# Two transformer layers: four attention kinds, top-k selection, squared-ReLU feed-forward

A Trainium2 kernel in raw Bass, and a series of changes to it. Each change is traced through the code, then its result is given.

Each layer projects the input, turns the queries and keys of each head into stacked tiles, runs 16 heads of kinds C, A, B and D as 20 jobs, and ends with an output projection, a layer norm and a squared-ReLU feed-forward part. SP moves head data into three slots of `stacks` and weight slabs into `wraw`; Pool sets the rows of ones and splits each slab into a high and a low part, with ACT making the high part of some slabs. For each job PE first computes scores in pieces, from which DVE takes row maxima in `largest`. It then computes transposed scores step by step in `score_t`, ACT exponentiates them, and `pv` accumulates the values in two PSUM banks. The pieces of each job after the first are spread over steps of the job before it. Counting semaphores such as `st_ready`, `s_ready`, `s_max`, `ones_set` and `stacked` order the engines, and DVE also waits on its own `chain` count.

## The inputs

The reference program's inputs, by name, type and shape:

~~~text
x: float32 [1, 1024, 1024]
w_in: float32 [2, 1024, 2596]
rel_bias: float32 [2, 4, 257]
sinks: float32 [2, 4]
diff_lambda: float32 [2, 4, 32]
diff_subln_g: float32 [2, 64]
w_out: float32 [2, 1024, 1024]
ln_g: float32 [2, 2, 1024]
ln_b: float32 [2, 2, 1024]
w_up: float32 [2, 1024, 4096]
w_down: float32 [2, 4096, 1024]
~~~

## The kernel

This version passes the check below. Parts that the changes do not touch are left out, as marked.

~~~python
from contextlib import ExitStack
import numpy as np
import concourse.bass as bass
from concourse import mybir
F32 = mybir.dt.float32
F32R = mybir.dt.float32r
BF16 = mybir.dt.bfloat16
I32 = mybir.dt.int32
U8 = mybir.dt.uint8
ALU = mybir.AluOpType
ACT = mybir.ActivationFunctionType
AX_X = mybir.AxisListType.X
D_MODEL, SEQ, DEPTH, CHUNK, HD = 1024, 1024, 2, 64, 64
P = 128
TILES = SEQ // P
KT = D_MODEL // P
H = 4
D_FF = 4 * D_MODEL
BAND_A, REL_CLIP = 9, 128
TOPK = 256
H_IDX, D_IDX = 4, 32
DQK_C = 32
LN_EPS = 1e-5
ALPHA = (2 * DEPTH) ** 0.25
BIG = 1e30
W = 512
BLK = 256
A_Q, A_K, A_V = 0, 256, 512
B_Q, B_K, B_V = 768, 1024, 1152
C_Q, C_K, C_V = 1280, 1536, 1792
D_Q, D_K, D_V = 2048, 2304, 2368
I_Q, P_IN = 2432, 2596
N_ABC, N_D, N_I = D_Q, I_Q - D_Q, P_IN - I_Q
GROUPS = [(I_Q, P_IN), (D_Q, I_Q)] + [(W * j, W * j + W) for j in (2, 3, 1, 0)]
RING = 4
RAW_RING = 3
V_ROW = H * (HD + 1)
BAND_T = 5
A_W = BAND_T * P
B_W = 2 * P
FF_CHUNKS = D_FF // W
FIRST_SEL = TOPK // P
SEL = list(range(FIRST_SEL, TILES))
SEL_N = [P * (i + 1) for i in SEL]
SEL_AT = [sum(SEL_N[:j]) for j in range(len(SEL))]
NSEL = len(SEL)
BY_DVE, BY_ACT = [4, 3, 1], [5, 2, 0]
COL = {j: c for c, j in enumerate(BY_DVE + BY_ACT)}
TAKE_AFTER = {10: 2, 23: 3}
PARTS = [(0, None), (1, 0), (1, 1)] + [(g, None) for g in range(2, len(GROUPS))]
SLAB_OUT = KT * len(PARTS)
SLAB_UP0 = SLAB_OUT + 2 * 2 * KT
LAST = FF_CHUNKS - 1
N_SLABS = SLAB_UP0 + 2 * KT + 2 * KT * LAST + 2 * KT
BY_SCALAR = list(range(KT + RING, 3 * KT)) + list(range(SLAB_OUT + RING, SLAB_UP0)) + list(range(N_SLABS - 2 * KT, N_SLABS))
def slab_up(c):
    return SLAB_UP0 if c == 0 else SLAB_UP0 + 2 * KT * c
def hidden_place(n):
    c, b = divmod(n, 8)
    half, f = divmod(b, 4) if c == 0 else (b % 2, b // 2)
    return c, f, half
def down_place(n):
    c, b = divmod(n, 16)
    if c < LAST:
        return c, b // 8, b % 8, b % 8
    half, col, t = b // 8, b // 4 % 2, b % 4
    return c, col, 4 * half + t, 4 * col + t
def slab_down(c):
    return SLAB_UP0 + 2 * KT * (c + 1) + (KT if c < LAST else 0)
def turn_bank(n):
    return 2 * (n % 4) + 1 if n >= 40 else n % 4
# ... lines 72 to 96 left out
RELEASE = _plan_releases()
HEADS = [(kind, h) for kind in "CABD" for h in range(H)]
DV = HD
JOBS = [(hd, m) for hd in range(len(HEADS)) for m in range(2 if HEADS[hd][0] == "C" else 1)]
C_JOBS = 2 * H
SCALE = {"A": HD ** -0.5, "B": HD ** -0.5, "C": DQK_C ** -0.5, "D": HD ** -0.5}
SLOT = [0, 1, 0, 1] + [2, 0, 1] * 4
STACK_DMAS = {"C": 12, "A": 6, "B": 6, "D": 6}
STACK_SLAB = SLAB_OUT + RING
def slot_before(hd):
    return max([g for g in range(hd) if SLOT[g] == SLOT[hd]], default=None)
def stacked_count(hd):
    return 16 * sum(STACK_DMAS[HEADS[g][0]] for g in range(hd + 1) if SLOT[g] == SLOT[hd])
def far_queries(kind, kt):
    return min(TILES, kt + {"A": BAND_T, "B": 2}.get(kind, TILES))
def key_order(kind, half):
    if kind == "B":
        return (0, 2, 1, 3) if half == 0 else (4, 6, 3, 5, 7)
    if kind == "A" and half:
        return (4, 0, 1, 2, 3, 5, 6, 7)
    return range(4 * half + 4)
def _steps():
    for job, (hd, _) in enumerate(JOBS):
        kind = HEADS[hd][0]
        for half in range(2):
            keys = key_order(kind, half)
            for at, kt in enumerate(keys):
                yield (job, kt, max(kt, 4 * half), min(far_queries(kind, kt), 4 * half + 4), half,
                       at == 0, at == len(keys) - 1)
STEPS = list(_steps())
N_STEPS = len(STEPS)
FIRST_STEP = [min(n for n, z in enumerate(STEPS) if z[0] == j) for j in range(len(JOBS))] + [N_STEPS]
HALF_END = [n for n, z in enumerate(STEPS) if z[6]]
HALF_OF = {n: m for m, n in enumerate(HALF_END)}
LAG, TURN_LAG = 2, 5
LAST_STEPS = TURN_LAG + 1
def first_key(kind, i):
    return {"A": max(0, i - BAND_T + 1), "B": max(0, i - 1)}.get(kind, 0)
def pieces(job):
    kind = HEADS[JOBS[job][0]][0]
    for i in range(TILES):
        k0 = first_key(kind, i)
        cut = max(k0, i - 1) if kind == "A" else min(i + 1, k0 + 4)
        if k0 < cut:
            yield i, 0, k0, cut
        if cut <= i:
            yield i, 1 if k0 < cut else 0, cut, i + 1
PIECES = [list(pieces(j)) for j in range(len(JOBS))]
PIECE_BASE = [sum(len(z) for z in PIECES[:j]) for j in range(len(JOBS) + 1)]
def at_step(n):
    if n >= N_STEPS:
        return len(JOBS) - 1, n - FIRST_STEP[-2], N_STEPS - FIRST_STEP[-2]
    j = STEPS[n][0]
    return j, n - FIRST_STEP[j], FIRST_STEP[j + 1] - FIRST_STEP[j]
def pieces_at(n):
    j, g, total = at_step(n)
    if j + 1 >= len(JOBS) or g >= total:
        return []
    span, count = -(-total * 5 // 8), len(PIECES[j + 1])
    return [p for p in range(count) if p * span // count == g]
def max_turn_at(n):
    j, g, total = at_step(n)
    return j + 1 < len(JOBS) and g == -(-total * 5 // 8) + 1
PAIR_JOB = {1: 1}
for _p in range(2, len(HEADS) // 2):
    PAIR_JOB[_p] = max(j for j, z in enumerate(JOBS) if z[0] == 2 * _p - 2)
def pair_turn_at(n):
    j, g, _ = at_step(n)
    for p, job in PAIR_JOB.items():
        if job == j and 1 <= g <= 4:
            return p, g - 1
    return None
def build(nc, x_in, w_in, bias_in, sinks_in, lam_in, subln_in, w_out, ln_g, ln_b, w_up, w_down,
          ident_in, cs64_in, cs32_in, bmask_in, lam0_in, selc_in, bias_t_in, resid, out):
    with ExitStack() as ctx:
# ... lines 172 to 177 left out
        S = {n: ctx.enter_context(nc.semaphore(n)) for n in sem_names}
        w_loaded = [ctx.enter_context(nc.semaphore(f"w_loaded{j}")) for j in range(RAW_RING)]
        stacked = [ctx.enter_context(nc.semaphore(f"stacked{j}")) for j in range(3)]
        const_loaded = ctx.enter_context(nc.semaphore("const_loaded"))
        x_first = [ctx.enter_context(nc.semaphore(f"x_first{t}")) for t in range(TILES)]
        at = [nc.sbuf_base]
        def region(n):
            at[0] = -(-at[0] // 32) * 32
            at[0] += n
            return at[0] - n
        def tensor(name, shape, dtype, offset=None):
            size = int(np.prod(shape[1:])) * mybir.dt.size(dtype)
            return nc.alloc_sbuf_tensor_at(name, [P] + list(shape[1:]), dtype,
                                           offset=region(size) if offset is None else offset)
# ... lines 192 to 242 left out
        hidden = [tensor(f"hidden{j}", [P, W], F32, V0 + 4 * W * j) for j in range(4)]
        assert score_bytes + 16 * SEQ <= 4 * SEQ * TILES + 512
        stacks = [[tensor(f"stack{s_}{j}", [P, SEQ], F32R, place + 4 * SEQ * j) for j in range(4)]
                  for s_, place in enumerate((X0 + score_bytes, V0, place[5]))]
        late1 = tensor("late1", [P, SEQ], F32, place[7])
        late2 = tensor("late2", [P, SEQ], F32, place[7] + 4 * SEQ)
        free_d = R1 + 3 * blk_bytes
        junk = [tensor("junk", [P, SEQ], F32, free_d), late1]
        turn1 = tensor("turn1", [P, W], F32, free_d + 8 * W)
        turn2 = tensor("turn2", [P, W], F32, free_d + 12 * W)
        squares = tensor("squares", [P, 4, BLK], F32, free_d + 8 * W)
        other = tensor("other", [P, 4, HD], F32, R1 + 8 * H * P)
        bias_raw = tensor("bias_raw", [P, H, 2 * P], F32, R1)
        bias_hi = tensor("bias_hi", [P, H, 2 * P], F32R, R1 + blk_bytes)
        bias_lo = tensor("bias_lo", [P, H, 2 * P], F32R, R1 + blk_bytes + 8 * H * P)
        selmask = tensor("selmask", [P, 2 * sum(SEL_N)], BF16, X0)
        signs = tensor("signs", [P, 2, SEQ], BF16, X0 + score_bytes + 8 * SEQ)
        const_raw = tensor("const_raw", [P, 5 * P], F32, V0)
# ... lines 261 to 302 left out
        ps = ctx.enter_context(nc.psum_tensor("ps", [P, 8, W], F32))
        def block(c0, n, t0=0, nt=TILES):
            return raw[c0 // BLK][:, t0:t0 + nt, c0 % BLK:c0 % BLK + n]
        first = ctx.enter_context(ExitStack())
        blk = first.enter_context(nc.Block())
        @blk.sync
        def _(sp):
            sp.dma_start(const_raw[:, 0:P], ident_in).then_inc(const_loaded, 16)
            sp.dma_start(const_raw[:, P:5 * P], bmask_in).then_inc(const_loaded, 16)
            sp.dma_start(cs64[:], cs64_in).then_inc(const_loaded, 16)
            sp.dma_start(cs32[:], cs32_in).then_inc(const_loaded, 16)
            sp.dma_start(selc[:], selc_in).then_inc(const_loaded, 16)
            for t in range(TILES):
                sp.dma_start(x[:, t, :], x_in[0, P * t:P * t + P, :]).then_inc(x_first[t], 16)
            sp.wait_ge(const_loaded, 80)
        @blk.vector
        def _(dve):
            nc.vector.memset(zero[:], 0.0)
            nc.vector.memset(halves[:].bitcast(F32), 1.0).then_inc(S["chain"], 1)
            dve.wait_ge(S["chain"], 1)
            nc.vector.memset(halves[:, CHUNK:P].bitcast(F32), 0.0)
            dve.wait_ge(const_loaded, 80)
            nc.vector.tensor_copy(ident_r[:], const_raw[:, 0:P])
            nc.vector.tensor_copy(ident_bf[:], const_raw[:, 0:P])
            nc.vector.tensor_copy(bmask[:], const_raw[:, P:3 * P])
            nc.vector.tensor_copy(bmask_t[:], const_raw[:, 3 * P:5 * P])
            nc.vector.memset(minus_big[:].bitcast(F32), -float(2 ** 100)).then_inc(S["chain"], 1)
            dve.wait_ge(S["chain"], 2)
        first.close()
        for s in list(S.values()):
# ... lines 333 to 337 left out
        def of_layer(a):
            n = len(a.shape)
            names = " ".join("abcdef"[:n])
            return a[bass.ds(layer, 1)].rearrange(f"{names} -> ({names[:3]}) {names[4:]}")
# ... lines 342 to 357 left out
        def _(sp):
            for dst, src in ((sinks[:], sinks_in), (subln[:], subln_in), (lam0[:], lam0_in)):
                sp.dma_start(dst, src[bass.ds(layer, 1)].partition_broadcast(P).rearrange("p a b -> p (a b)")
                             ).then_inc(S["misc_loaded"], 16)
            sp.dma_start(lam4[:], lam_in[bass.ds(layer, 1)].partition_broadcast(P).rearrange(
                "p a b c -> p (a b) c")).then_inc(S["misc_loaded"], 16)
            def stack(hd):
                kind, h = HEADS[hd]
                tiles, earlier = stacks[SLOT[hd]], slot_before(hd)
                sp.wait_ge(S["qk_lo"], 4 * (hd // 2 + 1))
                if earlier is not None:
                    sp.wait_ge(S["st_ready"], FIRST_STEP[max(j for j, z in enumerate(JOBS) if z[0] == earlier) + 1])
                elif SLOT[hd] == 2:
                    sp.wait_ge(S["qk_ready"], 8)
                    sp.wait_ge(S["ones_set"], 5)
                r0 = HD * (h % 2)
                if kind == "C":
                    moves = [(tiles[2 * m + side], DQK_C * x, parts[x_part], r0 + DQK_C * m, DQK_C)
                             for m in range(2)
                             for side, parts, order in ((0, q_parts, (0, 1, 0)), (1, k_parts, (0, 0, 1)))
                             for x, x_part in enumerate(order)]
                else:
                    rk = {"A": r0, "B": HD * (h // 2), "D": 0}[kind]
                    moves = [(tiles[0], 0, q_parts[0], r0, HD), (tiles[0], HD, q_parts[1], r0, HD),
                             (tiles[1], 0, k_parts[0], rk, HD), (tiles[1], HD, k_parts[0], rk, HD),
                             (tiles[2], 0, q_parts[0], r0, HD), (tiles[3], 0, k_parts[1], rk, HD)]
                assert len(moves) == STACK_DMAS[kind]
                for dst, to, src, row, n in moves:
                    sp.dma_start(dst[to:to + n, :].bitcast(F32), src[row:row + n, :].bitcast(F32)
                                 ).then_inc(stacked[SLOT[hd]], 16)
            for n in range(N_SLABS):
                if n == STACK_SLAB:
                    for hd in range(len(HEADS)):
                        stack(hd)
                if n >= RAW_RING:
                    sp.wait_ge(S["w_lo"], n - RAW_RING + 1)
                src, k, a, b = slab_source(n)
                sp.dma_start(wraw[n % RAW_RING][:, 0:b - a],
                             src[bass.ds(layer, 1), P * k:P * k + P, a:b].rearrange("a p n -> (a p) n")
                             ).then_inc(w_loaded[n % RAW_RING], 16)
        @blk.gpsimd
        def _(pool):
            def ones_rows():
                pool.wait_ge(S["roped"], 1)
                pool.wait_ge(S["w_lo"], STACK_SLAB)
                for m, (slot, side) in enumerate(((0, 1), (0, 3), (1, 1), (1, 3))):
                    nc.gpsimd.memset(stacks[slot][side][96:97, :].bitcast(F32), 1.0).then_inc(S["ones_set"], 1)
                    pool.wait_ge(S["ones_set"], m + 1)
                pool.wait_ge(S["qk_ready"], 8)
                nc.gpsimd.memset(stacks[2][3][HD:HD + 1, :].bitcast(F32), 1.0).then_inc(S["ones_set"], 1)
                for slot, hd in ((0, 2), (1, 3)):
                    pool.wait_ge(S["ones_set"], 5 + slot)
                    pool.wait_ge(S["st_ready"], FIRST_STEP[2 * hd + 2])
                    nc.gpsimd.memset(stacks[slot][3][HD:HD + 1, :].bitcast(F32), 1.0).then_inc(S["ones_set"], 1)
                pool.wait_ge(S["ones_set"], 7)
            rounded = 0
            for n in range(N_SLABS):
                if n == STACK_SLAB:
                    ones_rows()
                _, _, a, b = slab_source(n)
                j, w, loaded = n % RING, b - a, wraw[n % RAW_RING][:, 0:b - a]
                pool.wait_ge(w_loaded[n % RAW_RING], 16 * (n // RAW_RING + 1))
                if n >= RING:
                    done, value = RELEASE[n - RING]
                    pool.wait_ge(S[done], value)
                if n in BY_SCALAR:
                    pool.wait_ge(S["w_hi_act"], BY_SCALAR.index(n) + 1)
                else:
                    rounded += 1
                    nc.gpsimd.tensor_copy(whi[j][:, 0:w], loaded).then_inc(S["w_hi"], 1)
                    pool.wait_ge(S["w_hi"], rounded)
                nc.gpsimd.tensor_tensor(wlo[j][:, 0:w], loaded, whi[j][:, 0:w].bitcast(F32),
                                        ALU.subtract).then_inc(S["w_lo"], 1)
        @blk.tensor
        def _(pe):
            mm = nc.tensor.matmul
            def turn_stream(cols, base, tiles=range(TILES), before=lambda t: None):
                for t in tiles:
                    for c in range(2):
# ... lines 437 to 446 left out
            def of_x(t, k):
                return x[:, t, P * k:P * k + P]
            def of_mix(t, k):
                return mix[:, k // 2, t, P * (k % 2):P * (k % 2) + P]
            def product(n0, w, hi, lo, bank_free, ready, tiles=range(TILES), bank0=0):
                for k in range(KT):
                    j = (n0 + k) % RING
# ... lines 454 to 468 left out
            def project(part):
                g, half = PARTS[part]
                def free(bank):
# ... lines 472 to 475 left out
                    elif g == 2:
                        pe.wait_ge(S["i_relu"], NSEL * H_IDX)
                    elif g > 2:
                        pe.wait_ge(S["p_out"], 8 * (g - 1) + bank + 1)
# ... lines 480 to 524 left out
            def score(job, p):
                hd, m = JOBS[job]
                kind, h = HEADS[hd]
                i, _, ka, kb = PIECES[job][p]
                s_ = PIECE_BASE[job] + p
                if p == 0 and m == 0:
                    pe.wait_ge(stacked[SLOT[hd]], stacked_count(hd))
                if s_ >= 2:
                    pe.wait_ge(S["s_max"], s_ - 1)
                o = ps[:, s_ % 2, 0:P * (kb - ka)]
                masked = kb == i + 1 and (kind == "C" or (kind == "D" and i < FIRST_SEL))
                at_q, at_k = slice(P * i, P * i + P), slice(P * ka, P * kb)
                tiles = stacks[SLOT[hd]]
                if kind == "C":
                    q, k = tiles[2 * m:2 * m + 2]
                    last = mm(o, q[0:3 * DQK_C, at_q], k[0:3 * DQK_C, at_k], start=True, stop=not masked)
                else:
                    mm(o, tiles[0][:, at_q], tiles[1][:, at_k], start=True, stop=False)
                    last = mm(o, tiles[2][0:HD, at_q], tiles[3][0:HD, at_k], start=False, stop=not masked)
                if masked:
                    n = P * (kb - ka)
                    last = mm(o[:, n - CHUNK:n], first_half[0:1, :], minus_big[0:1, :], start=False, stop=True)
                last.then_inc(S["s_ready"], 1)
            def turn_max(job):
                pe.wait_ge(S["m_ready"], job + 1)
                pe.wait_ge(S["qk_lo"], 4 * (1 + max([0] + [p for p in PAIR_JOB if PAIR_JOB[p] < job])))
                if job:
                    pe.wait_ge(S["m_copied"], job)
                nc.tensor.transpose(ps[0:TILES, 4, 0:P], mr[:, job % 2, :].bitcast(F32), ident).then_inc(S["m_turned"], 1)
            def score_t(n):
                job, kt, a, b, _, _, _ = STEPS[n]
                hd, m = JOBS[job]
                kind, h = HEADS[hd]
                if n == FIRST_STEP[job]:
                    pe.wait_ge(S["m_row"], 16 * (job + 1))
                    pe.wait_ge(S["ones_set"], max(4, min(7, hd + 1)))
                    if kind == "A":
                        pe.wait_ge(S["bias_t_ready"], 1)
                    if kind == "D":
                        pe.wait_ge(S["masks_ready"], NSEL)
                if n >= 2:
                    pe.wait_ge(S["p_done"], n - 1)
                o = ps[:, 2 + n % 2, 0:P * (b - a)]
                at_k, at_q = slice(P * kt, P * kt + P), slice(P * a, P * b)
                tiles = stacks[SLOT[hd]]
                def to(i, c0=0, c1=P):
                    return o[:, P * (i - a) + c0:P * (i - a) + c1]
                if kind == "C":
                    q, k = tiles[2 * m:2 * m + 2]
                    last = mm(o, k[0:97, at_k], q[0:97, at_q], start=True, stop=a > kt)
                else:
                    mm(o, tiles[1][:, at_k], tiles[0][:, at_q], start=True, stop=False)
                    last = mm(o, tiles[3][0:HD + 1, at_k], tiles[2][0:HD + 1, at_q], start=False,
                              stop=kind == "A" and a > kt + 1 and b <= kt + BAND_T - 1)
                if kind == "A":
                    end = min(b, kt + 2)
                    if a < end:
                        near = slice(P * (a - kt), P * (end - kt))
                        mm(o[:, 0:P * (end - a)], ident_r[:], bias_hi[:, h, near], start=False, stop=False)
                        last = mm(o[:, 0:P * (end - a)], ident_r[:], bias_lo[:, h, near], start=False,
                                  stop=b <= kt + BAND_T - 1)
                    if b == kt + BAND_T:
                        last = mm(to(b - 1, CHUNK, P), first_half[0:1, :], minus_big[0:1, :], start=False, stop=True)
                if kind == "B":
                    last = mm(o, ident_bf[:], bmask_t[:, P * (a - kt):P * (b - kt)], start=False, stop=True)
                if kind == "C" and a == kt or kind == "D" and a == kt and kt < FIRST_SEL:
                    last = mm(to(kt, 0, CHUNK), second_half[0:1, :], minus_big[0:1, :], start=False,
                              stop=kind == "C" or b <= FIRST_SEL)
                if kind == "D":
                    for i in range(max(a, FIRST_SEL), b):
                        c = 2 * SEL_AT[i - FIRST_SEL] + P * kt
                        last = mm(to(i), selmask[:, c:c + P], ident_bf[:], start=False, stop=i == b - 1)
                last.then_inc(S["st_ready"], 1)
            def values(kind, h, kt):
                if kind == "D":
                    return raw_d[:, kt, D_V - D_Q:N_D + 1]
                return {"A": v_a, "B": v_b, "C": v_c}[kind][:, kt, h // 2 if kind == "B" else h, :]
            def pv(n):
                job, kt, a, b, half, fresh, end = STEPS[n]
                kind, h = HEADS[JOBS[job][0]]
                turn = 2 * job + half
                pe.wait_ge(S["p_done"], n + 1)
                if turn >= 2:
                    pe.wait_ge(S["o_evac"], turn - 1)
                mm(ps[0:HD + 1, 5 + turn % 2, P * (a - 4 * half):P * (b - 4 * half)], values(kind, h, kt),
                   probT[n % 4][:, 0:P * (b - a)], start=fresh, stop=end).then_inc(S["pv_done"], 1)
            def turn_out(turn):
                pe.wait_ge(S["o_evac"], turn + 1)
                if turn:
                    pe.wait_ge(S["o_out"], turn)
                for t in range(4):
                    last = nc.tensor.transpose(ps[:, 7, 65 * t:65 * t + 65], oe[turn % 2][0:65, P * t:P * t + P],
                                               ident[0:65, 0:65])
                last.then_inc(S["o_turned"], 1)
            pe.wait_ge(S["p_out"], 8 * len(GROUPS))
            pe.wait_ge(S["roped"], 1)
            for j in range(4):
# ... lines 622 to 662 left out
            pe.wait_ge(S["t_lo"], 40)
            def up(c, halves=(0, 1)):
                for k in range(KT):
                    n = slab_up(c) + k + (KT * halves[0] if c == 0 else 0)
# ... lines 667 to 733 left out
        def _(act):
            def split_hi(dst, base, groups=range(16)):
                for n in groups:
                    t, c = divmod(n, 2)
                    act.wait_ge(S["t_ready"], base + n + 1)
                    nc.scalar.activation(dst[:, 4 * c:4 * c + 4, P * t:P * t + P],
                                         ps[:, turn_bank(base + n), :].rearrange("p (j q) -> p j q", j=4),
                                         ACT.Copy).then_inc(S["t_hi"], 1)
            def weights_hi(slabs):
                for n in slabs:
# ... lines 744 to 748 left out
                    nc.scalar.activation(whi[n % RING][:, 0:b - a], wraw[n % RAW_RING][:, 0:b - a], ACT.Copy
                                         ).then_inc(S["w_hi_act"], 1)
            def take_projection(g, tiles=range(TILES)):
                a, b = GROUPS[g]
                for t in tiles:
# ... lines 754 to 790 left out
            for h in range(H_IDX + 1):
                act.wait_ge(S["ik_lo"], 2 if h < H_IDX else 4)
                for j, part in enumerate((0, 1, 0) if h < H_IDX else (0, 0, 1)):
                    dst, src, row = (iq[h], iq_parts[part], D_IDX * h) if h < H_IDX else (ik, ik_parts[part], 0)
                    act.dma_start(dst[D_IDX * j:D_IDX * j + D_IDX, :].bitcast(F32),
                                  src[row:row + D_IDX, :].bitcast(F32)).then_inc(S["i_stacked"], 16)
            weights_hi(range(2 * KT + RING, 3 * KT))
            take_projection(1, range(4, TILES))
# ... lines 799 to 824 left out
            def take_turn(p, j):
                act.wait_ge(S["qk_ready"], 4 * p + j + 1)
                if j == 0 and p >= 1:
                    for hd in (2 * p - 2, 2 * p - 1):
                        act.wait_ge(stacked[SLOT[hd]], stacked_count(hd))
                dst = (q_parts if j < 2 else k_parts)[0][:, W * (j % 2):W * (j % 2) + W]
                nc.scalar.activation(dst, ps[:, 4, :], ACT.Copy).then_inc(S["qk_hi"], 1)
            def take_max(job):
# ... lines 833 to 838 left out
                if kind == "B":
                    if h >= 2:
                        act.wait_ge(S["o_out"], 2 * job - 2)
                    nc.scalar.activation(es[:, h % 2, :], mr[:, job % 2, :].bitcast(F32), ACT.Exp, bias=sinks[:, h:h + 1],
                                         scale=SCALE["B"]).then_inc(S["es_ready"], 1)
                act.wait_ge(S["m_copied"], job + 1)
                row = stacks[SLOT[hd]][2 * m][96:97, :] if kind == "C" else stacks[SLOT[hd]][2][HD:HD + 1, :]
                act.dma_start(row.bitcast(F32), mT[0:TILES, :].bitcast(F32)).then_inc(S["m_row"], 16)
            def exponent(n):
                job, kt, a, b, _, _, _ = STEPS[n]
                act.wait_ge(S["st_ready"], n + 1)
                if n >= 4:
                    act.wait_ge(S["pv_done"], n - 3)
                nc.scalar.activation(probT[n % 4][:, 0:P * (b - a)], ps[:, 2 + n % 2, 0:P * (b - a)], ACT.Exp,
                                     scale=SCALE[HEADS[JOBS[job][0]][0]]).then_inc(S["p_done"], 1)
            def evacuate(turn):
                act.wait_ge(S["pv_done"], HALF_END[turn] + 1)
                if turn >= 2:
                    act.wait_ge(S["o_turned"], turn - 1)
                nc.scalar.activation(oe[turn % 2][0:65, :], ps[0:65, 5 + turn % 2, :], ACT.Copy).then_inc(S["o_evac"], 1)
# ... lines 859 to 870 left out
            def load_norm(j):
                for dst, src in ((gain, ln_g), (shift, ln_b)):
                    act.dma_start(dst[:], of_layer(src)[j:j + 1, :].partition_broadcast(P).rearrange(
                        "p a d -> p (a d)")).then_inc(S["gb_loaded"], 16)
# ... lines 875 to 880 left out
            def relu(n):
                act.wait_ge(S["u_ready"], n + 1)
                if n >= 4:
                    act.wait_ge(S["u_lo"], n - 3)
                _, f, half = hidden_place(n)
                nc.scalar.activation(hidden[n % 4][:], ps[:, 2 * f + half, :], ACT.Relu).then_inc(S["u_relu"], 1)
            def hidden_hi(n):
                c, f, half = hidden_place(n)
                act.wait_ge(S["u_square"], n + 1)
                nc.scalar.activation(hhi[c % 2][:, f, W * half:W * half + W], hidden[n % 4][:],
                                     ACT.Copy).then_inc(S["u_hi"], 1)
            def take_hidden(first, n):
                for m in range(first, first + n):
                    relu(m)
                    if m > first:
                        hidden_hi(m - 1)
                hidden_hi(first + n - 1)
# ... lines 898 to 909 left out
        def _(dve):
            v_ = nc.vector
            steps = [0]
            def then(ins):
                steps[0] += 1
                ins.then_inc(S["chain"], 1)
                dve.wait_ge(S["chain"], steps[0])
            def then_next_but_one(ins):
                steps[0] += 1
                ins.then_inc(S["chain"], 1)
                dve.wait_ge(S["chain"], steps[0] - 1)
            def rsqrt(v, n, a, b, ib):
                then(v_.tensor_scalar(ib[:, 0:n], v.bitcast(I32), 1, None, ALU.arith_shift_right))
# ... lines 923 to 928 left out
            def split_lo(dst, hi, base, groups=range(16)):
                for n in groups:
                    t, c = divmod(n, 2)
                    dve.wait_ge(S["t_hi"], base + n + 1)
                    at_ = (slice(None), slice(4 * c, 4 * c + 4), slice(P * t, P * t + P))
                    v_.tensor_tensor(dst[at_], ps[:, turn_bank(base + n), :].rearrange("p (j q) -> p j q", j=4),
                                     hi[at_].bitcast(F32), ALU.subtract).then_inc(S["t_lo"], 1)
            def rope(v, heads, cs, half, t0, nt, scratch):
                v = v.rearrange("p t (h s d) -> p t h s d", s=2, d=half)
                a, b = v[:, :, :, 0, :], v[:, :, :, 1, :]
                shape = (P, nt, heads, half)
                cos, sin = (cs[:, j, t0:t0 + nt, :].unsqueeze(2).broadcast_to(shape) for j in range(2))
                n = nt * heads * half
                u, w = (z[:, 0:n].rearrange("p (t h d) -> p t h d", t=nt, h=heads) for z in scratch)
                v_.tensor_tensor(u, b, sin, ALU.mult)
                then(v_.tensor_tensor(w, a, sin, ALU.mult))
                v_.tensor_tensor(a, a, cos, ALU.mult)
                then(v_.tensor_tensor(b, b, cos, ALU.mult))
                v_.tensor_tensor(a, a, u, ALU.subtract)
                then(v_.tensor_tensor(b, b, w, ALU.add))
# ... lines 949 to 989 left out
            def seg(j):
                return scores[:, SEL_AT[j]:SEL_AT[j] + SEL_N[j]]
            def compare(j, threshold, op, total):
                c = COL[j]
                return v_.tensor_scalar(compared[:, c % 2, 0:SEL_N[j]], seg(j), threshold, 0.0, op,
                                        ALU.add, accum_out=total[:, c:c + 1])
            for j in COL:
                then_next_but_one(compare(j, 0.0, ALU.is_ge, count))
            dve.wait_ge(S["chain"], steps[0])
            then(v_.tensor_scalar(sgn[:], count[:], float(TOPK), None, ALU.is_ge))
            then(v_.tensor_tensor(rank[:], sgn[:], selc[:, 0, :], ALU.mult))
# ... lines 1001 to 1010 left out
            for bit in range(30, -1, -1):
                for j in BY_DVE:
                    then_next_but_one(compare(j, cand[:, COL[j]:COL[j] + 1].bitcast(F32), ALU.is_ge, count))
                v_.tensor_scalar(cand2[:], cand[:], (1 << bit) >> 1, None, ALU.bitwise_xor)
                dve.wait_ge(S["chain"], steps[0])
                dve.wait_ge(S["k_counted"], 3 * (31 - bit))
                then(v_.tensor_tensor(flip[:], count[:], limit[:], ALU.is_lt))
# ... lines 1018 to 1024 left out
            for j in BY_ACT:
                then_next_but_one(compare(j, cand2[:, COL[j]:COL[j] + 1].bitcast(F32), ALU.is_ge, count))
            dve.wait_ge(S["chain"], steps[0])
            then(v_.tensor_tensor(flip[:, 3:6], count[:, 3:6], rank[:, 3:6], ALU.is_ge))
            then(v_.tensor_tensor(cand[:, 3:6], cand[:, 3:6], flip[:, 3:6], ALU.add))
# ... lines 1030 to 1037 left out
            def above():
                for j in COL:
                    then(compare(j, thr[:, COL[j]:COL[j] + 1], ALU.is_gt, count2))
                then(v_.tensor_scalar(count2[:], count2[:], -1.0, float(TOPK), ALU.mult, ALU.add))
            def select(j):
                n, c = SEL_N[j], COL[j]
                eq, run = late1[:, 0:n], late2[:, 0:n]
                then(v_.tensor_scalar(eq, seg(j), thr[:, c:c + 1], None, ALU.is_equal))
                then(v_.tensor_tensor_scan(run, eq, eq, 0.0, ALU.add, ALU.max))
                then(v_.scalar_tensor_tensor(out=eq, in0=run, scalar=count2[:, c:c + 1], in1=eq,
                                             op0=ALU.is_le, op1=ALU.mult))
                then(v_.scalar_tensor_tensor(out=eq, in0=seg(j), scalar=thr[:, c:c + 1], in1=eq,
                                             op0=ALU.is_gt, op1=ALU.add))
                mask = selmask[:, 2 * SEL_AT[j]:2 * SEL_AT[j] + n]
                v_.tensor_scalar(mask, eq, -1.0, BIG, ALU.add, ALU.mult).then_inc(S["masks_ready"], 1)
                dve.wait_ge(S["masks_ready"], j + 1)
            def scale_bias(h):
                then(v_.tensor_scalar(bias_a[:, h], bias_a[:, h], far[:, h:h + 1], HD ** 0.5, ALU.subtract, ALU.mult))
                v_.memset(bias_a[0:CHUNK, h, 2 * P - CHUNK:2 * P], -BIG)
            def turn_bias():
                for h in range(H):
                    then(v_.tensor_scalar(bias_raw[:, h], bias_raw[:, h], far[:, h:h + 1], HD ** 0.5,
                                          ALU.subtract, ALU.mult))
                then(v_.memset(bias_raw[CHUNK:P, :, 0:CHUNK], -float(2 ** 100)))
                then(v_.tensor_copy(bias_hi[:], bias_raw[:]))
                v_.tensor_tensor(bias_lo[:], bias_raw[:], bias_hi[:].bitcast(F32), ALU.subtract
                                 ).then_inc(S["bias_t_ready"], 1)
            def largest(job, p):
                hd, m = JOBS[job]
                kind, h = HEADS[hd]
                i, c, ka, kb = PIECES[job][p]
                s_, n = PIECE_BASE[job] + p, P * (kb - ka)
                dve.wait_ge(S["s_ready"], s_ + 1)
                if s_ >= 2:
                    dve.wait_ge(S["s_max"], s_ - 1)
                if kind == "C" or (kind == "D" and i < FIRST_SEL):
                    add = zero[:, 0:1].broadcast_to((P, n))
                elif kind == "A":
                    add = bias_a[:, h, 2 * P - n:2 * P] if kb == i + 1 else farmask[:, 3 * P - n:3 * P]
                elif kind == "B":
                    add = bmask[:, B_W - n:B_W]
                else:
                    at_ = 2 * SEL_AT[i - FIRST_SEL]
                    add = selmask[:, at_ + P * ka:at_ + P * kb]
                v_.tensor_tensor_reduce(
                    out=junk[kind == "D"][:, W * (s_ % 2):W * (s_ % 2) + n], in0=ps[:, s_ % 2, 0:n], in1=add, scale=-SCALE[kind],
                    scalar=nsinks[:, h:h + 1] if kind == "B" else 3e38,
                    op0=ALU.add, op1=ALU.min, accum_out=nm[:, job % 2, c, i:i + 1]).then_inc(S["s_max"], 1)
            def row_max(job):
                kind = HEADS[JOBS[job][0]][0]
                first = min([i for i, c, _, _ in PIECES[job] if c == 1], default=TILES)
                dve.wait_ge(S["s_max"], PIECE_BASE[job + 1])
                a, b = nm[:, job % 2, 0, :], nm[:, job % 2, 1, :]
                if first < TILES:
                    then(v_.tensor_tensor(a[:, first:TILES], a[:, first:TILES], b[:, first:TILES], ALU.min))
                v_.tensor_scalar(mr[:, job % 2, :], a, 1.0 / SCALE[kind], None, ALU.mult).then_inc(S["m_ready"], 1)
            def take_output(turn):
                job, half = divmod(turn, 2)
# ... lines 1096 to 1114 left out
            def square_c(t0):
                o = mix[:, 2, t0:t0 + 4, :]
                then(v_.tensor_tensor(squares[:], o, o, ALU.mult))
                then(v_.tensor_reduce(ms[:, 4 * t0:4 * t0 + 16].rearrange("p (t h) -> p t h", t=4),
                                      squares[:].rearrange("p t (h d) -> p t h d", d=HD), AX_X, ALU.add))
            def norm_c(t0):
                o = mix[:, 2, t0:t0 + 4, :].rearrange("p t (h d) -> p t h d", d=HD)
                shape = (P, 4, H, HD)
                sc = rs1[:, 4 * t0:4 * t0 + 16].rearrange("p (t h) -> p t h", t=4).unsqueeze(3)
                then(v_.tensor_tensor(o, o, sc.broadcast_to(shape), ALU.mult))
                then(v_.tensor_tensor(o, o, subln[:].unsqueeze(1).unsqueeze(1).broadcast_to(shape), ALU.mult))
            def take_lo(p, j):
                at_ = (slice(None), slice(W * (j % 2), W * (j % 2) + W))
                hi, lo = q_parts if j < 2 else k_parts
                dve.wait_ge(S["qk_hi"], 4 * p + j + 1)
                v_.tensor_tensor(lo[at_], ps[:, 4, :], hi[at_].bitcast(F32), ALU.subtract).then_inc(S["qk_lo"], 1)
            def between(job):
# ... lines 1132 to 1136 left out
                if job in (1, 2):
                    scale_bias(2 * (job - 1))
                    scale_bias(2 * (job - 1) + 1)
                if job == 3:
                    dve.wait_ge(S["bias_t_loaded"], 16)
                    turn_bias()
                    then(v_.memset(farmask[:], 0.0))
                    then(v_.memset(farmask[CHUNK:P, 0:CHUNK], -BIG))
                if job in (4, 5):
                    rope(block(B_Q, BLK, 4 * (job - 4), 4), 4, cs64, 32, 4 * (job - 4), 4, (turn1, turn2))
                if job == 6:
                    rope(block(B_K, P), 2, cs64, 32, 0, TILES, (turn1, turn2))
                    v_.memset(flip[:], 0).then_inc(S["roped"], 1)
# ... lines 1150 to 1175 left out
            for n in range(N_STEPS + LAST_STEPS):
# ... lines 1177 to 1182 left out
                if n < N_STEPS and at_step(n)[1] == -(-at_step(n)[2] * 5 // 8):
                    if at_step(n)[0] + 1 < len(JOBS):
                        row_max(at_step(n)[0] + 1)
                    between(at_step(n)[0])
            dve.wait_ge(S["o_out"], 2 * len(JOBS))
            v_.memset(flip[:], 0).then_inc(S["mix_done"], 1)
            split_lo(mlo, mhi, 16)
            dve.wait_ge(S["x_loaded"], 16)
            def statistics(t, col):
                v_.bn_stats(bn[:, t, col, :], x[:, t, W * col:W * col + W]).then_inc(S["halves"], 1)
            def sum_out(half):
                for n in range(8 * half, 8 * half + 8):
# ... lines 1195 to 1197 left out
                    v_.scalar_tensor_tensor(out=xs, in0=xs, scalar=ALPHA, in1=ps[:, n % 8, :],
                                            op0=ALU.mult, op1=ALU.add).then_inc(S["o_sum"], 1)
                    if n > 8 * half:
                        dve.wait_ge(S["o_sum"], n)
                        statistics(4 * half + (n - 1) % 4, (n - 1) // 4 % 2)
                dve.wait_ge(S["o_sum"], 8 * half + 8)
                statistics(4 * half + 3, 1)
            def norm(t0, halves):
                dve.wait_ge(S["halves"], halves)
                for t in range(t0, t0 + 4):
                    ins = v_.bn_aggr(mv[:, t, :], bn[:, t, :, :])
# ... lines 1209 to 1211 left out
                for t in range(t0, t0 + 4):
# ... lines 1213 to 1215 left out
                    v_.scalar_tensor_tensor(out=xs, in0=xs, scalar=rs1[:, t - t0:t - t0 + 1], in1=shift[:],
                                            op0=ALU.mult, op1=ALU.add).then_inc(S["ln_done"], 1)
            sum_out(0)
            dve.wait_ge(S["gb_loaded"], 32)
# ... lines 1220 to 1224 left out
            def square(n):
                dve.wait_ge(S["u_relu"], n + 1)
                v_.tensor_tensor(hidden[n % 4][:], hidden[n % 4][:], hidden[n % 4][:], ALU.mult
                                 ).then_inc(S["u_square"], 1)
            def hidden_lo(n):
                c, f, half = hidden_place(n)
                at_ = (slice(None), f, slice(W * half, W * half + W))
                dve.wait_ge(S["u_hi"], n + 1)
                v_.tensor_tensor(hlo[c % 2][at_], hidden[n % 4][:], hhi[c % 2][at_].bitcast(F32),
                                 ALU.subtract).then_inc(S["u_lo"], 1)
            def take_hidden(first, n):
                for m in range(first, first + n):
                    square(m)
                    if m > first:
                        hidden_lo(m - 1)
                hidden_lo(first + n - 1)
# ... lines 1241 to 1271 left out
    def cs(dim):
        inv = np.float32(10000.0) ** (-np.arange(0, dim, 2, dtype=np.float32) / np.float32(dim))
        ang = (np.arange(SEQ, dtype=np.float32)[:, None] * inv[None, :].astype(np.float32)).astype(np.float32)
        both = np.stack([np.cos(ang), np.sin(ang)]).astype(np.float32)
        return np.ascontiguousarray(both.reshape(2, TILES, P, dim // 2).transpose(2, 0, 1, 3))
# ... lines 1277 to 1292 left out
def kernel(x, w_in, rel_bias, sinks, diff_lambda, diff_subln_g, w_out, ln_g, ln_b, w_up, w_down):
# ... lines 1294 to 1309 left out
    aps = [nc.dram_tensor(n, a.shape, mybir.dt.from_np(a.dtype), kind="ExternalInput").ap()
           for n, a in arrays.items()]
    resid = nc.dram_tensor("resid", (SEQ, D_MODEL), F32).ap()
    out = nc.dram_tensor("out_x", (1, SEQ, D_MODEL), F32, kind="ExternalOutput").ap()
# ... lines 1314 to 1317 left out
~~~

## The check

Each version is built for the chip and then run in the instruction-level simulator with its race detector on. The run must end, and the outputs must be finite and agree with the reference within bounds. A version can fail by a data race (a PSUM bank conflict among them), a semaphore race, a deadlock, NaN or inf, wrong values, a read of memory that it has not written, or a refusal by the build. The simulator fills memory that was never written with NaN and refuses most reads of bytes that still belong to an earlier tile.

## Change 1, to the kernel above

~~~diff
--- before.py
+++ after.py
@@ -1068,8 +1068,6 @@
                 i, c, ka, kb = PIECES[job][p]
                 s_, n = PIECE_BASE[job] + p, P * (kb - ka)
                 dve.wait_ge(S["s_ready"], s_ + 1)
-                if s_ >= 2:
-                    dve.wait_ge(S["s_max"], s_ - 1)
                 if kind == "C" or (kind == "D" and i < FIRST_SEL):
                     add = zero[:, 0:1].broadcast_to((P, n))
                 elif kind == "A":
@@ -1077,6 +1075,7 @@
                 elif kind == "B":
                     add = bmask[:, B_W - n:B_W]
                 else:
+                    dve.wait_ge(S["masks_ready"], NSEL)
                     at_ = 2 * SEL_AT[i - FIRST_SEL]
                     add = selmask[:, at_ + P * ka:at_ + P * kb]
                 v_.tensor_tensor_reduce(
~~~

The change drops the wait on `s_max` in `largest` and adds a wait on `masks_ready` for pieces that read `selmask`. Two things are to be checked: whether writes of `largest` to the same half of `junk`, two pieces apart, stay ordered without that wait, and whether `masks_ready` has all `NSEL` increments issued before the first such piece on the DVE queue.

`score` for piece `s_` still has `pe.wait_ge(S["s_max"], s_ - 1)` ahead of its matmuls, and its last matmul raises `s_ready` to `s_ + 1`. `largest` waits for that count. The chain is therefore: the reduction of piece `s_ - 2` finishes and raises `s_max`, PE passes its wait and writes bank `s_ % 2`, `s_ready` rises, and DVE writes the same half of `junk`. Pieces `s_ - 1` and `s_` use different halves, columns 0 to 511 and 512 to 1023, and a piece spans at most four tiles, 512 columns. The dropped wait repeated an order that PE already carries.

`select` raises `masks_ready` once for each of six `j` and keeps `dve.wait_ge(S["masks_ready"], j + 1)`. The first pieces that read `selmask` belong to job 16 and cover `i` = 2 to 7, all six segments. The given kernel passes while reading them with only DVE's queue order and the waits inside `select` behind it, so the selects stand ahead of their readers. `between` runs at the step after the span holding one job's pieces, so selects issued from it split no such group. The new wait finds six.

Verdict: it passes the check.

Result: the version passed the check.

## Change 2, to the kernel above

~~~diff
--- before.py
+++ after.py
@@ -119,10 +119,13 @@
     for job, (hd, _) in enumerate(JOBS):
         kind = HEADS[hd][0]
         for half in range(2):
-            keys = key_order(kind, half)
-            for at, kt in enumerate(keys):
-                yield (job, kt, max(kt, 4 * half), min(far_queries(kind, kt), 4 * half + 4), half,
-                       at == 0, at == len(keys) - 1)
+            order = [(kt, max(kt, 4 * half), min(far_queries(kind, kt), 4 * half + 4)) for kt in key_order(kind, half)]
+            met = set()
+            for at, (kt, a, b) in enumerate(order):
+                fresh = not met & set(range(a, b))
+                assert fresh or set(range(a, b)) <= met
+                met |= set(range(a, b))
+                yield job, kt, a, b, half, fresh, at == len(order) - 1
 STEPS = list(_steps())
 N_STEPS = len(STEPS)
 FIRST_STEP = [min(n for n, z in enumerate(STEPS) if z[0] == j) for j in range(len(JOBS))] + [N_STEPS]
@@ -1050,7 +1053,6 @@
                                              op0=ALU.is_gt, op1=ALU.add))
                 mask = selmask[:, 2 * SEL_AT[j]:2 * SEL_AT[j] + n]
                 v_.tensor_scalar(mask, eq, -1.0, BIG, ALU.add, ALU.mult).then_inc(S["masks_ready"], 1)
-                dve.wait_ge(S["masks_ready"], j + 1)
             def scale_bias(h):
                 then(v_.tensor_scalar(bias_a[:, h], bias_a[:, h], far[:, h:h + 1], HD ** 0.5, ALU.subtract, ALU.mult))
                 v_.memset(bias_a[0:CHUNK, h, 2 * P - CHUNK:2 * P], -BIG)
@@ -1077,6 +1079,7 @@
                 elif kind == "B":
                     add = bmask[:, B_W - n:B_W]
                 else:
+                    dve.wait_ge(S["masks_ready"], NSEL)
                     at_ = 2 * SEL_AT[i - FIRST_SEL]
                     add = selmask[:, at_ + P * ka:at_ + P * kb]
                 v_.tensor_tensor_reduce(
@@ -1140,7 +1143,7 @@
                 if job == 3:
                     dve.wait_ge(S["bias_t_loaded"], 16)
                     turn_bias()
-                    then(v_.memset(farmask[:], 0.0))
+                    v_.memset(farmask[:], 0.0)
                     then(v_.memset(farmask[CHUNK:P, 0:CHUNK], -BIG))
                 if job in (4, 5):
                     rope(block(B_Q, BLK, 4 * (job - 4), 4), 4, cs64, 32, 4 * (job - 4), 4, (turn1, turn2))
~~~

The change computes `fresh` from the query tiles already met, moves the `masks_ready` wait from `select` to `largest`, and drops the wait between the two `farmask` memsets. Two things are to be checked: whether the overlapping `farmask` memsets land in program order, and whether every query column that `pv` accumulates in `ps` keeps its earlier sums when a later step of the half starts with `fresh`.

`v_.memset(farmask[:], 0.0)` writes every partition and column. The next memset writes -BIG to partitions 64 to 127, columns 0 to 63, inside the same bytes. Without `then`, the clear raises no semaphore and nothing waits behind it; the last DVE op awaited there is the `bias_hi` copy in `turn_bias`. The second memset's own `then` waits only after that memset is issued. Two overlapping writes are unordered, a data race on `farmask` in `between(3)`.

`pv` passes `fresh` as `start`. For B, half 0, the keys run 0, 2, 1, 3: key 0 covers query tiles 0 and 1, and key 2 covers 2 and 3 and now counts as fresh. The Trainium skill, page "PSUM — Partial Sum Buffer", states that such a matmul clears the written-bits of its whole bank. Key 1 then overwrites tile 1, and key 0's share is lost. That would show only after the race has ended the run.

`select` also loses the wait that protects its read of `late1`. Its masks serve D, the last heads, while `farmask` is set up in job 3.

Verdict: it fails with a data race.

Result: the version failed with a data race.

~~~text
RaceCondition: Single-core race (core 0)
WRITE(farmask_61) without proper synchronization with prior op WRITE(farmask_61) which is DVE instruction #487, but this WRITE is only synchronized with DVE instructions through #485.
Prior Instruction I-14038 : DVE Memset out=[dt.uint32@farmask_61_set:[[192, 128], [1, 192]]] mode=Const constant=0 
Current Instruction I-14039 : DVE Memset out=[dt.bfloat16@farmask_61_set+24576:[[384, 64], [1, 64]]] mode=Const constant=61770  update:S[chain]++1
~~~

## Change 3, to the kernel above

~~~diff
--- before.py
+++ after.py
@@ -406,10 +406,8 @@
                 pool.wait_ge(S["qk_ready"], 8)
                 nc.gpsimd.memset(stacks[2][3][HD:HD + 1, :].bitcast(F32), 1.0).then_inc(S["ones_set"], 1)
                 for slot, hd in ((0, 2), (1, 3)):
-                    pool.wait_ge(S["ones_set"], 5 + slot)
                     pool.wait_ge(S["st_ready"], FIRST_STEP[2 * hd + 2])
                     nc.gpsimd.memset(stacks[slot][3][HD:HD + 1, :].bitcast(F32), 1.0).then_inc(S["ones_set"], 1)
-                pool.wait_ge(S["ones_set"], 7)
             rounded = 0
             for n in range(N_SLABS):
                 if n == STACK_SLAB:
~~~

The change removes the Pool waits on `ones_set` before the last two memsets of `ones_rows` and after them. Two things are to be checked: whether each count of `ones_set` that `score_t` and `stack` wait for still implies that the memset it stands for has finished, and whether the Pool work after `ones_rows` is right without the wait for seven.

`score_t` asks for `max(4, min(7, hd + 1))`: 4 for the C heads, 5 for head 4 in slot 2, 6 for head 5 in slot 0, and 7 from head 6 in slot 1. `stack` asks for 5. So count k has to mean that memsets 1 to k are done. The Trainium skill, page "GPSIMD Engine Reference", says that a Q7 core starts the next instruction after its share of the last one and that an instruction completes when all eight cores are done. Increments therefore arrive in issue order. The fifth, sixth and seventh memsets write row 64 of three different tensors, so no two of them share bytes. The waits for `st_ready` of 72 and 96 stay, which puts each memset after heads 2 and 3 have read the tile it changes.

After `ones_rows`, Pool reads `wraw` and writes `whi` and `wlo`. Each slab has its own waits on `w_loaded`, on the release of its ring slot, and on `w_hi` or `w_hi_act`. These operations take nothing from the ones rows. The seventh memset's reader, `score_t` of head 6, waits for seven by itself.

Verdict: it passes the check.

Result: the version passed the check.

## Change 4, to the kernel above

~~~diff
--- before.py
+++ after.py
@@ -369,7 +369,7 @@
                     sp.wait_ge(S["st_ready"], FIRST_STEP[max(j for j, z in enumerate(JOBS) if z[0] == earlier) + 1])
                 elif SLOT[hd] == 2:
                     sp.wait_ge(S["qk_ready"], 8)
-                    sp.wait_ge(S["ones_set"], 5)
+                    sp.wait_ge(S["ones_set"], 7)
                 r0 = HD * (h % 2)
                 if kind == "C":
                     moves = [(tiles[2 * m + side], DQK_C * x, parts[x_part], r0 + DQK_C * m, DQK_C)
~~~

The change raises the `ones_set` count that `stack` awaits before the first head of slot 2 from five to seven. Two things are to be checked: whether `q_parts` and `k_parts` still hold that head's pair when its DMAs run, and whether `ones_set` can reach seven from `st_ready` steps that the PE issues before `score` waits on `stacked[2]`.

Head 4 belongs to pair 2, and `stack` first waits for `qk_lo` of 12. The next overwrite of `q_parts` and `k_parts` is pair 3. `take_turn` for `p` = 3, `j` = 0 waits on `stacked` for heads 4 and 5 before it writes, and DVE's `take_lo` follows ACT through `qk_hi`. However long the DMAs are held back, pair 2 stays in place, so the source data is safe.

`ones_set` reaches 5 after `qk_ready` of 8, reaches 6 after `st_ready` of `FIRST_STEP[6]` = 72, and reaches 7 only after `st_ready` of `FIRST_STEP[8]`. Eight C jobs of 12 steps make that 96. Head 4 is job 8, and `pieces_at` puts its piece 0 at `g` = 0 of job 7, step 84. There `score` waits for `stacked[2]` to be 16 * 6 = 96.

With `score_t(0)` to `score_t(84)` issued, `st_ready` is at most 85. PE waits for SP's six DMAs. SP holds them until `ones_set` is 7. Pool holds the seventh memset until `st_ready` is 96. The missing eleven steps lie behind PE's wait, so the circle closes in a deadlock.

Verdict: it deadlocks.

Result: the version deadlocked.

~~~text
DeadlockException: Deadlock detected!
simulate(): machine quiescent with 6 timeline(s) still parked — deadlock:
  Core 0: PE waits for SP, SP waits for PL, PL waits for PE.
  The program has branches, so an instruction said to be still to come may never run.
  Core 0: PE is stuck at I-5096 (EventSemaphore, just before kernel.py:542): stacked2 (Sem168) is 0 and must be >= 96. SP I-717 (DMACopy, kernel.py:386) would add 16, but SP is stuck at it; 23 more instructions would add to it.
  Core 0: SP is stuck at I-717 (DMACopy, kernel.py:386): ones_set (Sem130) is 6 and must be >= 7. PL I-1939 (Memset, kernel.py:404) adds 1 on each pass of its loop, and PL is stuck in that loop at I-1954; 6 more instructions would add to it.
[cut]
~~~

## Change 5, to the kernel above

~~~diff
--- before.py
+++ after.py
@@ -584,7 +584,7 @@
                         last = mm(o[:, 0:P * (end - a)], ident_r[:], bias_lo[:, h, near], start=False,
                                   stop=b <= kt + BAND_T - 1)
                     if b == kt + BAND_T:
-                        last = mm(to(b - 1, CHUNK, P), first_half[0:1, :], minus_big[0:1, :], start=False, stop=True)
+                        last = mm(to(b - 1, CHUNK, P), first_half, minus_big[:], start=False, stop=True)
                 if kind == "B":
                     last = mm(o, ident_bf[:], bmask_t[:, P * (a - kt):P * (b - kt)], start=False, stop=True)
                 if kind == "C" and a == kt or kind == "D" and a == kt and kt < FIRST_SEL:
~~~

The change makes the far-edge mask matmul of the A heads in `score_t` contract over the whole of `first_half` and `minus_big` instead of row 0 alone. Two things are to be checked: whether every partition of both operands holds its intended value by then, and whether the sum over all partitions stays finite and gives the right mask after `exponent`.

`halves[:]` is set to 1.0 and `halves[:, CHUNK:P]` to 0.0, with a `chain` wait between the two, and `minus_big[:]` is set to `-float(2 ** 100)`. All three memsets span the full partition range, and DVE awaits `chain` at 2 before the first block closes. By its name `first_half` is a view of `halves`, so every partition carries what row 0 carries: one for keys 0 to 63 of the tile, zero for keys 64 to 127, and -2^100 in each of the 64 mask columns. Widening the contraction meets no unwritten byte.

One row gave 1 * -2^100. The sum over 128 equal rows is -2^107, exact as a power of two and inside the fp32 range of about 2^128. Keys 64 to 127 sum 128 zeros, so their scores keep their value. The output is the same region, queries 64 to 127 of tile `kt + 4`, with `start=False`, so other columns are untouched. Those queries lie nine chunks from keys 0 to 63, just outside `BAND_A`. `exponent` scales by 1/8 to about -2^104, and `Exp` gives 0 there, the same weight as for -2^97.

Verdict: it passes the check.

Result: the version passed the check.

## Change 6, to the kernel above

~~~diff
--- before.py
+++ after.py
@@ -574,7 +574,7 @@
                     last = mm(o, k[0:97, at_k], q[0:97, at_q], start=True, stop=a > kt)
                 else:
                     mm(o, tiles[1][:, at_k], tiles[0][:, at_q], start=True, stop=False)
-                    last = mm(o, tiles[3][0:HD + 1, at_k], tiles[2][0:HD + 1, at_q], start=False,
+                    last = mm(o, tiles[3][0:97, at_k], tiles[2][0:97, at_q], start=False,
                               stop=kind == "A" and a > kt + 1 and b <= kt + BAND_T - 1)
                 if kind == "A":
                     end = min(b, kt + 2)
~~~

The change widens the second matmul of the A, B and D heads in `score_t` from HD + 1 rows to 97 rows of `tiles[3]` and `tiles[2]`. Two things are to be checked: whether rows 65 to 96 of both operands have been written in every slot, `stacks[2]` included, and whether the products of those rows add nothing to the scores.

Head 4, kind A, is the first head to take the widened line, at step 96 in job 8, and `SLOT[4]` is 2. Its six moves in `stack` give `tiles[2]` and `tiles[3]` rows 0 to 63 each. Row 64 of `tiles[3]` comes from Pool's fifth memset, and row 64 of `tiles[2]` from the `m_row` DMA. Only C heads fill 96 rows of these two tiles, and their slots are 0 and 1. Rows 65 to 96 of `stacks[2][3]` therefore hold nothing of that tensor. It was laid by explicit offset from `place[5]`, so those bytes are not its own data. `tiles[3][0:97, at_k]` reads them, and the simulator refuses the read.

Rows 65 to 95 of slots 0 and 1 hold what the C heads left: query rows in `tiles[2]`, key rows in `tiles[3]`. Row 96 holds an old maximum against 1.0. Their products are not zero, so the scores of head 5 in slot 0 would be wrong as well. That is a second fault. Head 4 in slot 2 comes first, so the run stops at its first widened matmul, on memory not written.

Verdict: it reads memory that it has not written, or goes out of bounds.

Result: the version read memory that it had not written, or went out of bounds.

~~~text
RuntimeError: Attempt to read data for sbuf tensor stack23_125 (id: 82) accessed memory that's potentially conflicting with
  - raw6_75 (line 190, 
~~~
